# A change to a kernel

A Trainium2 kernel in raw Bass. Each change is traced through the code before it is run; then its result is given, and at the end why.

## The inputs

From the reference program:

~~~python
D_MODEL = 1024
BATCH = 1
SEQ = 512
DEPTH = 2
CTX_LEN = 256
GRID_W = 64
HEAD_DIM = 64
A_HEADS = 6
A_KV_HEADS = 2
B_HEADS = 6
B_KV_HEADS = 2
C_GROUPS = 4
C_GROUP_DIM = 64
A_Q = A_HEADS * HEAD_DIM
A_KV = A_KV_HEADS * HEAD_DIM
B_Q = B_HEADS * HEAD_DIM
B_KV = B_KV_HEADS * HEAD_DIM
C_WIDTH = C_GROUPS * C_GROUP_DIM
MIX_WIDTH = A_Q + B_Q + C_WIDTH
D_IN = A_Q + 2 * A_KV + B_Q + 2 * B_KV + C_WIDTH
WINDOW = 128
BLOCK = 128
D_FF = 2816
ROPE_THETA = 10000.0
NORM_EPS = 1e-6
N_MOD = 9
NEG_INF = -1e30
kernel_name = "hybrid_window_axial_fourier_macaron_dit"
_drawn_inputs = setup_inputs
def setup_inputs(seed: int = 0) -> dict:
    key = jax.random.key(seed)
    ks = jax.random.split(key, 24)
    f32 = jnp.float32
    nrm = lambda k, shape, s: jax.random.normal(k, shape, f32) * s
    gain = lambda k, shape: 1.0 + 0.02 * jax.random.normal(k, shape, f32)
    D, L = DEPTH, D_MODEL
    return {
        'x': nrm(ks[0], (BATCH, SEQ, D_MODEL), 1.0),
        'c': nrm(ks[1], (BATCH, D_MODEL), 1.0),
        'ctx': nrm(ks[2], (BATCH, CTX_LEN, D_MODEL), 1.0),
        'c_ctx': nrm(ks[3], (D_MODEL,), 1.0),
        'w_ada': nrm(ks[4], (D, L, N_MOD * L), 0.5 * L ** -0.5),
        'b_ada': nrm(ks[5], (D, N_MOD * L), 0.01),
        'g_ffn1': gain(ks[6], (D, L)),
        'g_mix': gain(ks[7], (D, L)),
        'g_ffn2': gain(ks[8], (D, L)),
        'w_in': nrm(ks[9], (D, L, D_IN), L ** -0.5),
        'g_qn': gain(ks[10], (D, HEAD_DIM)),
        'g_kn': gain(ks[11], (D, HEAD_DIM)),
        'sink': nrm(ks[12], (D, A_HEADS), 0.5),
        'w_four': nrm(ks[13], (D, C_GROUPS, C_GROUP_DIM, C_GROUP_DIM), C_GROUP_DIM ** -0.5),
        'w_out': nrm(ks[14], (D, MIX_WIDTH, L), MIX_WIDTH ** -0.5),
        'w1_gate': nrm(ks[15], (D, L, D_FF), L ** -0.5),
        'w1_up': nrm(ks[16], (D, L, D_FF), L ** -0.5),
        'w1_down': nrm(ks[17], (D, D_FF, L), D_FF ** -0.5),
        'w2_gate': nrm(ks[18], (D, L, D_FF), L ** -0.5),
        'w2_up': nrm(ks[19], (D, L, D_FF), L ** -0.5),
        'w2_down': nrm(ks[20], (D, D_FF, L), D_FF ** -0.5),
        'g_final': gain(ks[21], (L,)),
    }
def setup_inputs(seed=0):
    import zlib
    import numpy as np
    out = dict(_drawn_inputs(seed))
    spreads = {}
    factors = {'ctx': 2.857,
     'b_ada': 5.073,
     'g_ffn1': 8.0,
     'g_mix': 8.0,
     'g_ffn2': 8.0,
     'g_qn': 8.0,
     'g_kn': 8.0,
     'sink': 8.0,
     'g_final': 2.748}
    for name, (base, spread) in spreads.items():
        noise = np.random.default_rng([zlib.crc32(name.encode()), seed]).standard_normal(out[name].shape)
        drawn = base * np.exp(spread * noise) if base else spread * noise
        out[name] = __import__('jax').numpy.asarray(drawn.astype(out[name].dtype))
    for name, factor in factors.items():
        out[name] = (out[name] * factor).astype(out[name].dtype)
    return out
~~~

## The kernel

This version passes the check below. Parts that the changes do not touch are left out, as marked.

~~~python
from contextlib import ExitStack
import numpy as np
import concourse.bass as bass
from concourse import mybir
F32 = mybir.dt.float32
F32R = mybir.dt.float32r
BF16 = mybir.dt.bfloat16
ALU = mybir.AluOpType
ACT = mybir.ActivationFunctionType
AX = mybir.AxisListType
P = 128
D_MODEL, SEQ, CTX, DEPTH, D_FF = 1024, 512, 256, 2, 2816
GRID_W, HD, N_MOD = 64, 64, 9
NORM_EPS, NEG_INF, ROPE_THETA = 1e-6, -1e30, 10000.0
TOK = SEQ + CTX
KD = D_MODEL // P
NF = D_FF // P
GROUPS = 2
GF = NF // GROUPS
W_IN_TILES, W_OUT_TILES = 12, 8
# ... lines 21 to 33 stand in the diff
def w_in_width(layer, j):
    return TOK if layer < DEPTH - 1 or j in (VA, VB, KA, KB) else SEQ
# ... lines 36 to 41 left out
class Plan:
    def __init__(self):
# ... lines 44 to 47 left out
        for layer in range(DEPTH):
            last = layer == DEPTH - 1
            for kind in ("ffn1", "mix", "ffn2"):
# ... lines 51 to 57 left out
                    s["tiles"] = score_tiles(layer)
                    for i in range(len(s["tiles"])):
                        self.release.append(("exp_done", scores + i + 1))
                    scores += len(s["tiles"])
# ... lines 62 to 65 left out
                    r += W_IN_TILES + len(s["tiles"]) + W_OUT_TILES
                else:
                    for g in range(GROUPS):
                        for f in range(GF):
                            self.release.append(("silu_done", pairs + 1))
                            self.release.append(("prod_done", pairs + 1))
                            pairs += 1
                        for d in range(KD):
                            self.release.append(("resid_done", resid + 1))
# ... lines 75 to 101 stand in the diff
def turned_from(i, nb):
    return (i % 2) * (3 * SEQ - nb * P)
def key_blocks(branch, q):
# ... lines 105 to 111 stand in the diff
    ctx = ExitStack()
    with ctx:
        sem_of = {}
        def sem(name):
            sem_of[name] = ctx.enter_context(nc.semaphore(name))
            return sem_of[name]
        at = [nc.sbuf_base + 31 & ~31]
        def sb(name, shape, dt=F32, offset=None):
            size = int(np.prod(shape[1:])) * (2 if dt == BF16 else 4)
            if offset is None:
                offset = at[0]
                at[0] += size + 31 & ~31
            return nc.alloc_sbuf_tensor_at(name, shape, dt, offset=offset)
# ... lines 125 to 132 left out
        ident = sb("ident", [P, P])
# ... lines 134 to 136 left out
        modv = sb("modv", [P, 2, DEPTH * MODC])
        bias_ada = sb("bias_ada", [P, DEPTH * MODC])
        gain = sb("gain", [P, DEPTH * 3, KD])
        gain_final = sb("gain_final", [P, KD])
        qkg = sb("qkg", [P, DEPTH * 2])
        sinks = sb("sinks", [P, DEPTH * 6])
# ... lines 143 to 149 stand in the diff
        row_sum = sb("row_sum", [P, 4])
# ... lines 151 to 153 left out
        head_rms = sb("head_rms", [P, 12])
# ... lines 155 to 161 stand in the diff
        al = sb("al", [P, GF, TOK], F32R, work + 33792)
# ... lines 163 to 176 stand in the diff
        roped = sb("roped", [P, 2, TOK], F32, work + 24576)
        rot = sb("rot", [P, 2, SEQ], F32, work + 30720)
        ucos = sb("ucos", [P, 2, SEQ], F32, work + 34816)
        rope_tab = sb("rope_tab", [P, 2, SEQ], F32, work + 38912)
# ... lines 181 to 198 left out
        row = ctx.enter_context(nc.psum_tensor("row", [P, 1536], F32))
        side = row[:, 0:1024]
        bank = [ctx.enter_context(nc.psum_tensor("bank0", [P, 512], F32)), row[:, 1024:1536]]
# ... lines 202 to 206 left out
        whi_ready, wlo_ready, mm_done = sem("whi_ready"), sem("wlo_ready"), sem("mm_done")
# ... lines 208 to 217 stand in the diff
        resid_done, sq_done, acc_done, ssq_ready = sem("resid_done"), sem("sq_done"), sem("acc_done"), sem("ssq_ready")
# ... lines 219 to 262 left out
        def _(sp):
            sp.dma_start(cond[:], c_cols).then_inc(const_loaded, 16)
            sp.dma_start(bias_ada[:], b_ada).then_inc(const_loaded, 16)
            def load_w(t, slot, src, nk):
# ... lines 267 to 288 stand in the diff
            load_w(0, 0, w_gu[0, 0, 0], KD)
            load_w(1, 1, w_gu[0, 0, 1], KD)
            sp.dma_start(h[:, :, SEQ:TOK], ctx_t).then_inc(ctx_loaded, 16)
            for dst, src in ((gain, gains), (gain_final, g_final), (qkg, qk_gain), (sinks, sink), (chan, dft_chan)):
                sp.dma_start(dst[:], src).then_inc(more_loaded, 16)
            for s in stages:
                layer, n = s["layer"], s["n"]
                if s["kind"] == "mix":
# ... lines 297 to 300 left out
                    sp.wait_ge(x_ready, X_STEPS * (n + 1))
                    sp.dma_start(rope_tab[:], rope).then_inc(tab_loaded, 16)
                    sp.wait_ge(wf_zeroed, layer + 1)
# ... lines 304 to 311 left out
                    def load_stack(z):
                        branch, kv, slot = z // 2, z % 2, z % 2
                        first = (QA if branch == 0 else QB)[0]
# ... lines 315 to 321 left out
                        for half in range(2):
                            part = slice(half * HD, half * HD + HD)
# ... lines 324 to 345 left out
                for x in range(2 if n == 0 else 0, FFN_TILES):
                    g, y = divmod(x, 2 * GF + KD)
                    if y < 2 * GF:
# ... lines 349 to 355 stand in the diff
                for d in range(KD):
                    sp.wait_ge(out_ready, KD * p + d + 1)
                    sp.dma_start(out[:, d, a:b], h[:, d, a:b]).then_inc(out_stored, 16)
            sp.wait_ge(out_stored, 16 * 2 * KD)
        @block.gpsimd
        def _(pool):
            pool.memset(ones[:], 1.0).then_inc(consts_ready, 1)
            pool.memset(head_sel[:], 0.0).then_inc(consts_ready, 1)
            pool.memset(ident[:], 0.0).then_inc(consts_ready, 1)
# ... lines 365 to 368 left out
            pool.memset(head_sel[0:HD, 0:1], 1.0).then_inc(consts_ready, 1)
            pool.wait_ge(consts_ready, 7)
            pool.memset(head_sel[HD:P, 1:2], 1.0).then_inc(consts_ready, 1)
            pool.wait_ge(consts_ready, 8)
            for m in (ident, ident_b):
                pool.affine_select(out=m[:], in_=m[:], compare_op=ALU.not_equal, fill=1.0, base=0,
                                   pattern=[[-1, P]], channel_multiplier=1).then_inc(consts_ready, 1)
            pool.affine_select(out=band_mask[:, 0], in_=band_mask[:, 0], compare_op=ALU.is_ge, fill=NEG_INF,
# ... lines 377 to 395 stand in the diff
                        pool.wait_ge(sq_done, SQ_STEPS * (n - 1) + d + 1 + 2 * p)
                        if d == 0:
                            pool.wait_ge(ssq_ready, 2 * n)
                            pool.tensor_copy(acc[:, a:b], sq[:, 0, a:b]).then_inc(acc_done, 1)
# ... lines 400 to 407 stand in the diff
                pool.wait_ge(sq_first[1], d + 1)
                pool.wait_ge(acc_first[1], d - 1)
                pool.tensor_tensor(acc[:, SEQ:TOK], acc[:, SEQ:TOK], sq_ctx[:, d], ALU.add).then_inc(acc_first[1], 1)
            for s in stages:
                layer, n, ow = s["layer"], s["n"], s["out_width"]
                if s["kind"] == "mix":
# ... lines 414 to 426 left out
                    def split_out(k, issued):
                        pool.wait_ge(scaled_pool, (s["scores"] + issued) // 3 * 2 + max(0, issued % 3 - 1))
                        b, kv, q, g = s["tiles"][3 * k]
                        tr = s["scores"] // 3 + k
                        here, cols = slice(kv * HD, kv * HD + HD), slice(q * P, (q + 1) * P)
# ... lines 432 to 437 left out
                        pool.tensor_tensor(xl[here, 3 * b:3 * b + 3, cols], o,
                                           xh[here, 3 * b:3 * b + 3, cols].bitcast(F32), ALU.subtract).then_inc(olo_done, 1)
                    for i, (b, kv, q, g) in enumerate(s["tiles"]):
# ... lines 441 to 445 left out
                        pool.tensor_scalar(prob[:, i % P_RING, lo:TOK], prob[:, i % P_RING, lo:TOK], row_inv[:, i % 8:i % 8 + 1], None,
                                           ALU.mult).then_inc(scaled_pool, 1)
# ... lines 448 to 450 left out
                    for k in range(len(s["tiles"]) // 3 - 3, len(s["tiles"]) // 3):
                        split_out(k, len(s["tiles"]))
# ... lines 453 to 463 stand in the diff
            act.preload_act_table(ACT.Sqrt)
            def round_qk(q):
# ... lines 466 to 469 left out
                act.activation(qkh[:, q % 2, 0:width], roped[:, q % 2, 0:width], ACT.Copy).then_inc(qhi_done, 1)
            def head_std(j):
# ... lines 472 to 475 left out
                act.activation(head_rms[:, 0:n_], side[:, 0:n_], ACT.Sqrt, bias=eps[:], scale=1.0 / HD).then_inc(bstd_done, 1)
# ... lines 477 to 483 left out
            for j in range(W_IN_TILES):
                tt = t + j
# ... lines 486 to 512 left out
        def act_fourier(act, layer, between):
# ... lines 514 to 516 left out
            for c in range(2):
# ... lines 518 to 522 left out
                act.activation(fodd[:, c, 0:wo], odd[:, 0:wo], ACT.Copy).then_inc(fodd_done, 1)
                if c == 0:
                    round_fourier(act, layer, 0)
        def round_fourier(act, layer, c):
            wd = w_in_width(layer, UF[0])
            act.wait_ge(fsum_done, 2 * layer + c + 1)
            act.activation(xh[:, 6 + c, 0:wd], fsum[:, c, 0:wd], ACT.Copy).then_inc(fhi_done, 1)
        @block.scalar
        def _(act):
            def split_hi(t, slot, nk):
                act.wait_ge(w_loaded[slot], 16 * (t // 2 + 1))
# ... lines 534 to 559 stand in the diff
                act.activation(sq[:, d % 2, a:b], h[:, d, a:b], ACT.Square).then_inc(sq_done, 1)
            def std(n, width, p):
                a, b, o, _ = halves(width)[p]
                act.wait_ge(ssq_ready, 2 * n + p + 1)
                act.activation(rms[:, a // P:b // P], side[:, o:o + (b - a) // P], ACT.Sqrt, bias=eps[:],
                               scale=1.0 / D_MODEL).then_inc(std_done, 1)
# ... lines 566 to 573 left out
            def norm(n, width, layer, stage, resid=None):
# ... lines 575 to 593 left out
                for p, (a, b, _, c) in enumerate(halves(width)):
                    for d in range(KD):
# ... lines 596 to 602 left out
                        col = MODC * layer + 3 * KD * stage + d
# ... lines 604 to 628 stand in the diff
                    act.wait_ge(acc_first[0], d - 1)
                act.activation(sq[:, d % 2, 0:SEQ], h[:, d, 0:SEQ], ACT.Square).then_inc(sq_first[0], 1)
                if d == HALF + 1:
# ... lines 632 to 646 left out
            for s in stages:
                layer, n, width, ow = s["layer"], s["n"], s["width"], s["out_width"]
                t = s["t"]
                if s["kind"] == "mix":
                    act_w_in(act, s, split_hi)
                    tiles = s["tiles"]
                    for i in range(len(tiles) + LAG + 6):
# ... lines 654 to 677 left out
                        if i < len(tiles):
# ... lines 679 to 687 left out
                            act.activation(prob[:, i % P_RING, lo:TOK], ring[(s["r"] + W_IN_TILES + i) % 2][:, lo:TOK], ACT.Exp,
                                           bias=neg_max[:, i % 4:i % 4 + 1],
                                           accum_out=row_sum[:, i % 4:i % 4 + 1]).then_inc(exp_done, 1)
                    act.preload_act_table(ACT.Sqrt)
                    for d in range(W_OUT_TILES):
                        tt = t + W_IN_TILES + d + 1
                        if 0 < d < KD - 1:
                            split_hi(tt, tt % 2, NK[tt])
                        square_after(s, 0, n, d, ow)
                    norm(n + 1, stages[n + 1]["width"], layer, 2, s["resid"])
# ... lines 698 to 736 stand in the diff
                    nx = stages[n + 1]
# ... lines 738 to 815 left out
        def dve_attention(dve, s, split_lo):
            layer, tiles = s["layer"], s["tiles"]
            for i in range(len(tiles) + LAG + 6):
# ... lines 819 to 843 left out
                if 0 <= j < len(tiles):
# ... lines 845 to 849 left out
                    part = slice(g * P, (g + 1) * P)
                    dve.tensor_tensor(ptl[:, j // 3 % 2, 0:nb, part], row[:, c0:c0 + nb * P].rearrange("p (n q) -> p n q", q=P),
                                      pth[:, j // 3 % 2, 0:nb, part].bitcast(F32), ALU.subtract).then_inc(pt_ready, 1)
                k = i - LAG - 5
                if k >= 0 and k % 3 == 0 and k // 3 < len(tiles) // 3:
# ... lines 855 to 860 left out
                    dve.tensor_tensor(osum[here, k // 3 % 2], bank[0][here, 0:3 * P], corr[here, k // 3 % 2],
                                      ALU.add).then_inc(osum_done, 1)
        @block.vector
        def _(dve):
            def split_lo(t, slot, nk):
# ... lines 866 to 908 stand in the diff
                for c in range(2):
                    dve.tensor_scalar(vec_gate[:, c], modv[:, c, col + 2 * KD:col + 3 * KD], 1.0 if stage == 1 else 0.5, None,
                                      ALU.mult).then_inc(gate_ready, 1)
# ... lines 912 to 915 left out
                dve.reciprocal(rms_inv[:, a // P:b // P], rms[:, a // P:b // P]).then_inc(inv_done, 1)
# ... lines 917 to 925 stand in the diff
                    dve.wait_ge(vec_ready, 2 * (n + 1))
# ... lines 927 to 933 left out
                if layer is None:
                    late_residual(before, KD - 1)
                    invert(n, width, 1)
                    for p, (a, b, o, _) in enumerate(halves(width)):
                        dve.wait_ge(rstd_spread[p], n + 1)
                        for d in range(KD):
                            dve.scalar_tensor_tensor(out=h[:, d, a:b], in0=h[:, d, a:b], scalar=gain_final[:, d:d + 1],
                                                     in1=side[:, o:o + b - a], op0=ALU.mult, op1=ALU.mult).then_inc(out_ready, 1)
# ... lines 942 to 971 left out
            def early_residual(n, d, slot, width):
                a, b, o, c = halves(width)[0]
                dve.wait_ge(part_done, 2 * n + d - WHOLE + 1)
                dve.scalar_tensor_tensor(out=h[:, d, a:b], in0=ring[slot][:, o:o + b - a], scalar=vec_gate[:, c, d:d + 1],
                                         in1=h[:, d, a:b], op0=ALU.mult, op1=ALU.add).then_inc(part_resid, 1)
            def late_residual(before, d):
# ... lines 978 to 980 left out
                dve.scalar_tensor_tensor(out=h[:, d, a:b], in0=ring[(r0 + d) % 2][:, o:o + b - a], scalar=vec_gate[:, c, d:d + 1],
                                         in1=h[:, d, a:b], op0=ALU.mult, op1=ALU.add).then_inc(resid_done, 1)
            def sum_first(d):
# ... lines 984 to 986 left out
                else:
                    dve.wait_ge(acc_first[0], d)
# ... lines 989 to 1004 stand in the diff
                dve.tensor_tensor(modv[:, c, 0:FIRST_UNITS * UC], ring[1][:, 0:2 * FIRST_UNITS * UC].rearrange("p (m c) -> p c m", c=2)[:, c],
                                  bias_ada[:, 0:FIRST_UNITS * UC], ALU.add).then_inc(first_ready, 1)
            split_lo(0, 0, NK[0])
            norm(0, TOK, 0, 0)
            for s in stages:
                layer, n, width, ow = s["layer"], s["n"], s["width"], s["out_width"]
                t = s["t"]
                if s["kind"] == "mix":
# ... lines 1013 to 1016 left out
                    for d in range(W_OUT_TILES):
                        tt = t + W_IN_TILES + d
                        if 0 < d < KD - 1:
                            split_lo(tt + 1, (tt + 1) % 2, NK[tt + 1])
                        if d < WHOLE:
                            residual(tt + 1, d, (r_out + d) % 2, ow)
                        else:
                            early_residual(n, d, (r_out + d) % 2, ow)
                    norm(n + 1, stages[n + 1]["width"], layer, 2, (t + W_IN_TILES, r_out, ow))
# ... lines 1026 to 1063 stand in the diff
                    norm(n + 1, nx["width"], nx["layer"], 1 if nx["kind"] == "mix" else 0, (t - KD, 0, ow))
                else:
                    norm(n + 1, SEQ, None, None, (t - KD, 0, ow))
        def pe_mixer(pe, s, product, product_pair, last_products):
            layer, n, t, r, tiles = s["layer"], s["n"], s["t"], s["r"], s["tiles"]
# ... lines 1069 to 1246 left out
        def _(pe):
# ... lines 1248 to 1264 left out
            def last_products(n, tt, r, nk, xs_hi, xs_lo, width, at):
                first, second = halves(width)
# ... lines 1267 to 1280 left out
            def product_pair(n, tt, r, width):
                first, second = halves(width)
# ... lines 1283 to 1319 left out
            def spread_rstd(n, width, p):
                a, b, o, _ = halves(width)[p]
                pe.wait_ge(rwide[p], n + 1)
# ... lines 1323 to 1338 stand in the diff
                pe.wait_ge(ada_row_read, u + 1)
                for m in range(UC):
                    o = 2 * (UC * u + m)
                    last = pe.transpose(ring[1][:, o:o + 2], ada_rows[:, u % 2, m * P:(m + 1) * P], ident[0:2, 0:2])
                last.then_inc(first_turned, 1)
            for u in range(FIRST_UNITS):
                pe.wait_ge(ada_first_loaded[u], 16)
                if u >= 2:
                    pe.wait_ge(ada_row_read, u - 1)
                for k in range(KD):
# ... lines 1349 to 1360 stand in the diff
                layer, n, width, ow = s["layer"], s["n"], s["width"], s["out_width"]
# ... lines 1362 to 1365 left out
                def one(tt, slot):
                    pe.wait_ge(wlo_ready, tt + 1)
                    product(ring[slot], slot, KD, xh, xl, width)
                for g in range(GROUPS):
                    if g == 0:
                        product_pair(n, t, r, width)
                    else:
                        slot_free(pe, r)
# ... lines 1374 to 1385 stand in the diff
                    def down(tt, slot):
                        pe.wait_ge(wlo_ready, tt + 1)
                        product(ring[slot], slot, GF, ah, al, width,
                                k_wait=lambda k: pe.wait_ge(alo_done, a0 + max(k + 1, GF - 2)) if k == 0 or k >= GF - 2 else None)
# ... lines 1390 to 1396 stand in the diff
                    r += KD
                if n + 1 == len(stages):
                    sum_chunks(n + 1, ow, 1)
# ... lines 1400 to 1405 left out
    tiles = [run(b_k)] + pairs(b_q) + [run(a_k)] + pairs(a_q) + [run(a_v), run(b_v), run(u), run(u + P)]
# ... lines 1407 to 1433 left out
def kernel(**inputs):
# ... lines 1435 to 1439 left out
    tiles = lambda w, nt: c(w.reshape(DEPTH, -1, P, nt, P).transpose(0, 3, 2, 1, 4).reshape(DEPTH, nt, P, -1))
    gate_up = np.stack([np.stack([tiles(a[f"w{i}_gate"], NF), tiles(a[f"w{i}_up"], NF)], 2) for i in (1, 2)], 1)
    down = np.stack([a[f"w{i}_down"].reshape(DEPTH, GROUPS, GF, P, KD, P).transpose(0, 1, 4, 3, 2, 5) for i in (1, 2)], 1)
    rope, chan, lat, ctx = shape_constants()
    arrays = {
# ... lines 1445 to 1451 stand in the diff
        "qk_gain": c(np.tile(np.stack([a["g_qn"], a["g_kn"]], 1).reshape(DEPTH * 2, HD), (1, 2)).T),
        "sink": c(np.broadcast_to(a["sink"].reshape(1, -1), (P, DEPTH * 6))),
        "w_in": tiles(a["w_in"][:, :, columns_of_w_in()], W_IN_TILES),
        "w_four": a["w_four"],
        "w_out": tiles(a["w_out"][:, rows_of_w_out(), :], W_OUT_TILES),
# ... lines 1457 to 1463 left out
    build(nc, out=out, **args)
    result = run_bass_kernel_spmd(nc, [arrays], core_ids=[0]).results[0]["out"]
    return c(result.transpose(2, 1, 0).reshape(1, SEQ, D_MODEL))
~~~

## The check

Each version is built for the chip and then run in the instruction-level simulator with its race detector on. The run must end, and the outputs must be finite and agree with the reference within bounds. A version can fail by a data race, a semaphore race, a deadlock, NaN or inf, wrong values, a read of memory that it has not written, or a refusal by the build. The simulator fills memory that was never written with NaN and refuses most reads of bytes that still belong to an earlier tile.

## Change 1, to the kernel above

~~~diff
--- before.py
+++ after.py
@@ -21,13 +21,13 @@
 FFN_TILES = 2 * NF + GROUPS * KD
 SCALE = float(HD) ** -0.5
 ADA_COLS = 384
-ADA_UNITS = N_MOD * D_MODEL // ADA_COLS
-UNITS_PER_STAGE = ADA_UNITS // 3
 FIRST_UNITS = 4
-EARLY = 4
 UC = ADA_COLS // P
+FIRST_TILES = FIRST_UNITS * UC
+EARLY = 2 * KD - FIRST_TILES
 HALF = KD // 2
 MODC = N_MOD * KD
+MOD_TILES = DEPTH * MODC
 KB, QB, KA, QA, VA, VB, UF = 0, (1, 2, 3), 4, (5, 6, 7), 8, 9, (10, 11)
 ROPED = 8
 P_RING, LAG = 4, 3
@@ -75,27 +75,27 @@
                             resid += 1
                     t += FFN_TILES
                     r += FFN_TILES
-        self.ada, self.ada_slots = {}, [(-1, 0, e) for e in range(EARLY)]
-        parts = 2 * (DEPTH * ADA_UNITS - FIRST_UNITS)
+        self.ada, self.ada_after, where = {}, {}, {}
+        nxt, turn = FIRST_TILES + EARLY, 0
         for n in (0, 2, 3):
             for g in range(GROUPS):
                 for slot in range(GF + KD):
                     edge = (g, slot) == (0, 0) or g == GROUPS - 1 and slot >= GF + (3 if n == 0 else 0)
-                    if not edge and len(self.ada_slots) < parts:
-                        self.ada[n, g, slot] = len(self.ada_slots)
-                        self.ada_slots.append((n, g, slot))
-        assert len(self.ada_slots) == parts
-        self.ada_turns = {}
-        for v, (n, g, slot) in enumerate(self.ada_slots):
-            if n >= 0 and v % 2 == 1:
-                self.ada_turns[(n, g, slot + 1) if slot + 1 < GF + KD else (n, g + 1, 0)] = v
-        self.ada_after = {}
-        for v, (n, g, slot) in list(enumerate(self.ada_slots))[EARLY:]:
-            at = g * (GF + KD) + slot - 2
-            g, slot = divmod(at, GF + KD)
-            x = 2 if at < 0 else g * (2 * GF + KD) + (2 * slot + 4 if slot < GF else GF + slot + 3)
-            assert (n, x) not in self.ada_after
-            self.ada_after[n, x] = v
+                    if not edge:
+                        self.ada[n, g, slot] = list(range(nxt, min(nxt + 1 + turn % 2, MOD_TILES)))
+                        where.update({i: (n, g, slot) for i in self.ada[n, g, slot]})
+                        nxt += len(self.ada[n, g, slot])
+                        turn += 1
+            if n == 0:
+                assert nxt == MODC - KD
+        assert nxt == MOD_TILES
+        for i in range(FIRST_TILES + EARLY, MOD_TILES):
+            n, at = where[i][0], where.get(i - 2)
+            x = 2
+            if at is not None and (at[0], n) != (0, 2):
+                n, g, slot = at
+                x = g * (2 * GF + KD) + (2 * slot + 4 if slot < GF else GF + slot + 3)
+            self.ada_after.setdefault((n, x), []).append(i)
 def score_tiles(layer):
     blocks = 6 if layer < DEPTH - 1 else 4
     return [(b, kv, q, g) for b in range(2) for kv in range(2) for q in range(blocks) for g in range(3)]
@@ -105,7 +105,7 @@
     if q >= 4:
         return []
     return list(range(max(0, q - 1), min(3, q + 1) + 1)) if branch == 0 else [0, 1, 2, 3]
-def build(nc, x_t, ctx_t, c_cols, w_ada, b_ada, gains, g_final, qk_gain, sink, w_in, w_four, w_out,
+def build(nc, x_t, ctx_t, c_cols, c_rows, w_first, w_turned, b_ada, gains, g_final, qk_gain, sink, w_in, w_four, w_out,
           w_gu, w_down, rope, dft_chan, dft_lat, dft_ctx, out):
     plan = Plan()
     stages = plan.stages
@@ -143,7 +143,6 @@
         cond = sb("cond", [P, 2, KD])
         scond = sb("scond", [P, 2, KD])
         eps = sb("eps", [P, 1])
-        ada_sum = sb("ada_sum", [P, UC, 2])
         vec_scale = sb("vec_scale", [P, 2, KD])
         vec_gate = sb("vec_gate", [P, 2, KD])
         neg_max = sb("neg_max", [P, 4])
@@ -155,7 +154,6 @@
         head_inv = sb("head_inv", [P, 12])
         acc = sb("acc", [P, TOK])
         rstd = sb("rstd", [P, TOK])
-        ada_pack, ada_rest = rstd[:, 0:ADA_COLS], rstd[:, ADA_COLS:2 * ADA_COLS]
         work = at[0]
         room = nc.sbuf_usable_end - work
         ah = sb("ah", [P, GF, TOK], F32R, work)
@@ -163,14 +161,15 @@
         sil = sb("sil", [P, TOK], F32, work + 67584)
         atmp = sb("atmp", [P, TOK], F32, work + 70656)
         sq = sb("sq", [P, 2, TOK], F32, work + 67584)
-        ada_buf = sb("ada_buf", [P, KD, ADA_COLS], F32, work + 73728)
-        ada_acc = sb("ada_acc", [P, 2, ADA_COLS], F32, work + 86016)
-        ada_tmp = sb("ada_tmp", [P, 2, ADA_COLS], F32, work + 89088)
+        ada_tile = sb("ada_tile", [P, 2, D_MODEL], F32, work + 73728)
+        cond_row = sb("cond_row", [P, 2, D_MODEL], F32, work + 81920)
+        ada_prod = sb("ada_prod", [P, D_MODEL], BF16, work + 90112)
         assert room >= 92160, room
         ada_first = [sb(f"ada_first{i}", [P, KD, ADA_COLS], F32, work + 12288 * i) for i in range(4)]
         ada_rows = sb("ada_rows", [2, 2, ADA_COLS], F32, work + 61440)
         sq_ctx = sb("sq_ctx", [P, KD, CTX], F32, work)
         t1 = sb("t1", [P, 4, TOK], F32, work + 49152)
+        ada_early = sb("ada_early", [P, 2, D_MODEL], F32, work + 49152)
         v2 = sb("v2", [P, 2, 6, 2 * P], F32R, work)
         qkh = sb("qkh", [P, 2, TOK], F32R, work + 12288)
         qkl = sb("qkl", [P, 2, TOK], F32R, work + 18432)
@@ -208,10 +207,10 @@
         consts_ready = sem("consts_ready")
         cond_ready, qkg_ready = sem("cond_ready"), sem("qkg_ready")
         ada_first_loaded = [sem(f"ada_first_loaded{i}") for i in range(4)]
-        ada_loaded = [sem("ada_loaded_low"), sem("ada_loaded_high")]
-        ada_lat_done, ada_prod_done, ada_ctx_done = sem("ada_lat_done"), sem("ada_prod_done"), sem("ada_ctx_done")
-        ada_turned, ada_red_done, first_ready = sem("ada_turned"), sem("ada_red_done"), sem("first_ready")
-        ada_moved, ada_packed = sem("ada_moved"), sem("ada_packed")
+        ada_loaded = [sem("ada_loaded_even"), sem("ada_loaded_odd")]
+        early_loaded = [sem("early_loaded_even"), sem("early_loaded_odd")]
+        rows_loaded, rows_ready = sem("rows_loaded"), sem("rows_ready")
+        ada_done, ada_biased, first_ready = sem("ada_done"), sem("ada_biased"), sem("first_ready")
         ada_row_mm, ada_row_read, first_turned = sem("ada_row_mm"), sem("ada_row_read"), sem("first_turned")
         gate_ready = sem("gate_ready")
         silu_done, prod_done, ahi_done, alo_done = sem("silu_done"), sem("prod_done"), sem("ahi_done"), sem("alo_done")
@@ -267,22 +266,21 @@
                 if t >= 2:
                     sp.wait_ge(wlo_ready, t - 1)
                 sp.dma_start(raw[:, slot, 0:nk * P], src).then_inc(w_loaded[slot], 16)
-            def load_ada(v):
-                if v is None:
-                    return
-                ks = slice(v % 2 * HALF, v % 2 * HALF + HALF)
-                if v >= 2:
-                    sp.wait_ge(ada_lat_done, (v - 1) * HALF)
-                    sp.wait_ge(ada_prod_done, (v - 1) * HALF)
-                sp.dma_start(ada_buf[:, ks], w_ada[v // 2 + FIRST_UNITS][:, ks]).then_inc(ada_loaded[v % 2], 16)
+            def load_ada(i):
+                if i >= FIRST_TILES + 2:
+                    sp.wait_ge(ada_done, 2 * (i - FIRST_TILES - 1))
+                sp.dma_start(ada_tile[:, i % 2], w_turned[i - FIRST_TILES]).then_inc(ada_loaded[i % 2], 16)
+            def load_early(i):
+                sp.dma_start(ada_early[:, i % 2], w_turned[i - FIRST_TILES]).then_inc(early_loaded[i % 2], 16)
             def load_first(u):
-                sp.dma_start(ada_first[u][:], w_ada[u]).then_inc(ada_first_loaded[u], 16)
-            load_ada(0)
-            load_ada(1)
+                sp.dma_start(ada_first[u][:], w_first[u]).then_inc(ada_first_loaded[u], 16)
             load_first(0)
+            sp.dma_start(cond_row[:], c_rows).then_inc(rows_loaded, 16)
+            load_ada(FIRST_TILES)
+            load_ada(FIRST_TILES + 1)
             load_first(1)
-            load_ada(2)
-            load_ada(3)
+            load_early(FIRST_TILES + 2)
+            load_early(FIRST_TILES + 3)
             load_first(2)
             load_first(3)
             sp.dma_start(h[:, :, 0:SEQ], x_t).then_inc(x_loaded, 16)
@@ -349,7 +347,10 @@
                         load_w(s["t"] + x, y % 2, w_gu[j, g * GF + y // 2, y % 2], KD)
                     else:
                         load_w(s["t"] + x, y % 2, w_down[j, g, y - 2 * GF], GF)
-                    load_ada(plan.ada_after.get((n, x)))
+                    if (n, x) == (2, 2):
+                        sp.dma_start(cond_row[:], c_rows).then_inc(rows_loaded, 16)
+                    for i in plan.ada_after.get((n, x), []):
+                        load_ada(i)
             sp.wait_ge(stored[0], 32 * 4 * DEPTH)
             sp.wait_ge(stored[1], 32 * 4 * DEPTH)
             for p, (a, b, _, _) in enumerate(halves(SEQ)):
@@ -377,19 +378,6 @@
                                base=0, pattern=[[1, P]], channel_multiplier=-1)
             pool.affine_select(out=band_mask[:, 1], in_=band_mask[:, 1], compare_op=ALU.is_ge, fill=NEG_INF,
                                base=0, pattern=[[-1, P]], channel_multiplier=1).then_inc(consts_ready, 1)
-            def ada_ctx(v):
-                if v is None:
-                    return
-                u = v // 2
-                for k in range(max(1, v % 2 * HALF), v % 2 * HALF + HALF):
-                    pool.wait_ge(ada_prod_done, u * KD + k + 1)
-                    if k == 1:
-                        if u > 0:
-                            pool.wait_ge(ada_packed, 2 * u)
-                        pool.tensor_tensor(ada_acc[:, 1], ada_tmp[:, 0], ada_tmp[:, 1], ALU.add).then_inc(ada_ctx_done, 2)
-                    else:
-                        pool.wait_ge(ada_ctx_done, u * KD + k)
-                        pool.tensor_tensor(ada_acc[:, 1], ada_acc[:, 1], ada_tmp[:, k % 2], ALU.add).then_inc(ada_ctx_done, 1)
             def sum_squares(n, width, ds=range(KD - 1)):
                 for d in ds:
                     for p, (a, b) in enumerate([(0, width)] if d < WHOLE else [(a, b) for a, b, _, _ in halves(width)]):
@@ -400,8 +388,6 @@
                         else:
                             pool.wait_ge(acc_done, ACC_STEPS * (n - 1) + d)
                             pool.tensor_tensor(acc[:, a:b], acc[:, a:b], sq[:, d % 2, a:b], ALU.add).then_inc(acc_done, 1)
-            for v in range(EARLY):
-                ada_ctx(v)
             pool.wait_ge(sq_first[1], 2)
             pool.tensor_tensor(acc[:, SEQ:TOK], sq_ctx[:, 0], sq_ctx[:, 1], ALU.add).then_inc(acc_first[1], 1)
             for d in range(2, KD - 1):
@@ -453,11 +439,7 @@
                     pool.wait_ge(olo_done, (s["scores"] + len(s["tiles"])) // 3)
                     sum_squares(n + 1, ow)
                     continue
-                for g in range(GROUPS):
-                    for slot in range(GF + KD):
-                        ada_ctx(plan.ada.get((n, g, slot)))
-                        if g == GROUPS - 1 and GF <= slot < GF + KD - 1:
-                            sum_squares(n + 1, ow, [slot - GF])
+                sum_squares(n + 1, ow)
         def act_w_in(act, s, split_hi):
             layer, t = s["layer"], s["t"]
             e0, q0 = W_IN_TILES * layer, 8 * layer
@@ -534,26 +516,6 @@
                 if t >= 2:
                     act.wait_ge(mm_done, t - 1)
                 act.activation(whi[:, slot, 0:nk * P], raw[:, slot, 0:nk * P], ACT.Copy).then_inc(whi_ready, 1)
-            def ada_products(v, first, count):
-                if v is None:
-                    return
-                u = v // 2
-                if first == 0:
-                    act.wait_ge(ada_loaded[v % 2], (u + 1) * 16)
-                for k in range(v % 2 * HALF + first, v % 2 * HALF + first + count):
-                    if u * KD + k >= 2:
-                        act.wait_ge(ada_ctx_done, u * KD + (k - 1))
-                    act.activation(ada_tmp[:, k % 2], ada_buf[:, k], ACT.Copy, scale=scond[:, 1, k:k + 1]).then_inc(ada_prod_done, 1)
-            def ada_move(v):
-                if v is None:
-                    return
-                u = v // 2
-                act.wait_ge(ada_lat_done, (u + 1) * KD)
-                act.wait_ge(ada_ctx_done, (u + 1) * KD)
-                if u > 0:
-                    act.wait_ge(ada_packed, 2 * u)
-                act.activation(ada_rest[0:HD], ada_acc[HD:P, 0], ACT.Copy).then_inc(ada_moved, 1)
-                act.activation(ada_rest[HD:P], ada_acc[0:HD, 1], ACT.Copy).then_inc(ada_moved, 1)
             def square(n, d, a, b):
                 if d >= 2:
                     act.wait_ge(acc_done, ACC_STEPS * (n - 1) + d - 1)
@@ -604,25 +566,22 @@
                         act.activation(xh[:, d, a:b], t1[:, d % 4, a:b], ACT.Identity, bias=modv[:, c, col:col + 1]).then_inc(mod_done, 1)
                     if p == 0 and stage != 1:
                         act.preload_act_table(ACT.Silu)
+            def make_rows(times):
+                act.wait_ge(rows_loaded, 16 * times)
+                act.activation(cond_row[:], cond_row[:], ACT.Silu).then_inc(rows_ready, 1)
             act.preload_act_table(ACT.Silu)
             act.wait_ge(const_loaded, 16 * 2)
             act.activation(scond[:], cond[:], ACT.Silu).then_inc(cond_ready, 1)
+            make_rows(1)
             act.preload_act_table(ACT.Sqrt)
             def read_row(u):
                 act.wait_ge(ada_row_mm, u + 1)
                 if u >= 2:
                     act.wait_ge(first_turned, u - 1)
                 act.activation(ada_rows[:, u % 2], ring[0][0:2, u % 2 * SEQ:u % 2 * SEQ + ADA_COLS], ACT.Copy).then_inc(ada_row_read, 1)
-            act.wait_ge(cond_ready, 1)
-            ada_products(0, 0, HALF)
-            ada_products(1, 0, HALF)
             read_row(0)
-            ada_move(1)
-            ada_products(2, 0, HALF)
             read_row(1)
-            ada_products(3, 0, HALF)
             read_row(2)
-            ada_move(3)
             act.wait_ge(x_loaded, 16)
             for d in range(KD):
                 if d >= 2:
@@ -698,39 +657,33 @@
                     continue
                 for g in range(GROUPS):
                     p0 = s["pairs"] + g * GF
-                    def pair(tt, f, pi, nk_next, split=True, v=None, turn=None):
+                    def pair(tt, f, pi, nk_next, split=True):
                         if split:
                             split_hi(tt + 1, 1, KD)
                         else:
                             split_hi(tt + 2, 0, nk_next)
-                        ada_move(turn)
-                        ada_products(v, 0, HALF // 2)
                         act.wait_ge(mm_done, tt + 1)
                         if pi > 0:
                             act.wait_ge(prod_done, pi)
                         act.activation(sil[:, 0:width], ring[0][:, 0:width], ACT.Silu).then_inc(silu_done, 1)
                         if split:
                             split_hi(tt + 2, 0, nk_next)
-                        ada_products(v, HALF // 2, HALF // 2)
                         act.wait_ge(prod_done, pi + 1)
                         act.activation(ah[:, f, 0:width], atmp[:, 0:width], ACT.Copy).then_inc(ahi_done, 1)
                     act.preload_act_table(ACT.Silu)
                     for i in range(GF):
-                        pair(t + 2 * i, i, p0 + i, KD if i < GF - 1 else GF, split=i > 0 or g > 0,
-                             v=plan.ada.get((n, g, i)), turn=plan.ada_turns.get((n, g, i)))
+                        pair(t + 2 * i, i, p0 + i, KD if i < GF - 1 else GF, split=i > 0 or g > 0)
+                        if (n, g, i) == (2, 0, 0):
+                            make_rows(2)
                     t += 2 * GF
                     if g == 0:
                         for d in range(KD):
                             split_hi(t + d + 1, (d + 1) % 2, NK[t + d + 1])
-                            ada_move(plan.ada_turns.get((n, g, GF + d)))
-                            ada_products(plan.ada.get((n, g, GF + d)), 0, HALF)
                     else:
                         act.preload_act_table(ACT.Sqrt)
                         for d in range(KD):
                             if d < KD - 1:
                                 split_hi(t + d + 1, (d + 1) % 2, NK[t + d + 1])
-                            ada_move(plan.ada_turns.get((n, g, GF + d)))
-                            ada_products(plan.ada.get((n, g, GF + d)), 0, HALF)
                             square_after(s, KD, n, d, ow)
                     t += KD
                 if n + 1 < len(stages):
@@ -866,43 +819,28 @@
                 dve.wait_ge(whi_ready, t + 1)
                 dve.tensor_tensor(wlo[:, slot, 0:nk * P], raw[:, slot, 0:nk * P], whi[:, slot, 0:nk * P].bitcast(F32),
                                   ALU.subtract).then_inc(wlo_ready, 1)
-            def ada_lat(v, first, count):
-                if v is None:
-                    return
-                u = v // 2
-                if first == 0:
-                    dve.wait_ge(ada_loaded[v % 2], (u + 1) * 16)
-                for k in range(v % 2 * HALF + first, v % 2 * HALF + first + count):
-                    if k == 0:
-                        if u > 0:
-                            dve.wait_ge(ada_packed, 2 * u)
-                        dve.tensor_scalar(ada_acc[:, 0], ada_buf[:, 0], scond[:, 0, 0:1], None, ALU.mult).then_inc(ada_lat_done, 1)
-                    else:
-                        dve.wait_ge(ada_lat_done, u * KD + k)
-                        dve.scalar_tensor_tensor(out=ada_acc[:, 0], in0=ada_buf[:, k], scalar=scond[:, 0, k:k + 1],
-                                                 in1=ada_acc[:, 0], op0=ALU.mult, op1=ALU.add).then_inc(ada_lat_done, 1)
-            def ada_fold(v):
-                if v is None:
-                    return
-                u = v // 2
-                dve.wait_ge(ada_moved, 2 * u + 2)
-                if u > 0:
-                    dve.wait_ge(ada_turned, u)
-                for c, part in ((0, slice(0, HD)), (1, slice(HD, P))):
-                    dve.tensor_tensor(ada_pack[part], ada_acc[part, c], ada_rest[part], ALU.add).then_inc(ada_packed, 1)
-            def ada_read(v):
-                if v is None:
-                    return
-                u = v // 2
-                dve.wait_ge(ada_turned, u + 1)
-                dve.tensor_reduce(ada_sum[:], bank[0][:, 0:ADA_COLS].rearrange("p (m c k) -> p m c k", c=2, k=HD), AX.X,
-                                  ALU.add).then_inc(ada_red_done, 2)
-                dve.wait_ge(ada_red_done, u * 4 + 2)
-                cols = bass.ds((u + FIRST_UNITS) * UC, UC)
+            def ada_columns(i, tile):
+                if i > FIRST_TILES:
+                    dve.wait_ge(ada_done, 2 * (i - FIRST_TILES) - 1)
                 for c in range(2):
-                    dve.tensor_tensor(modv[:, c, cols], ada_sum[:, :, c], bias_ada[:, cols], ALU.add).then_inc(ada_red_done, 1)
+                    dve.scalar_tensor_tensor(out=ada_prod[:] if c == 0 else tile, in0=tile, scalar=1.0, in1=cond_row[:, c], op0=ALU.mult,
+                                             op1=ALU.mult, accum_out=modv[:, c, i:i + 1]).then_inc(ada_done, 1)
+            def ada_bias(a, b):
+                dve.wait_ge(ada_done, 2 * (b - FIRST_TILES))
+                dve.tensor_tensor(modv[:, :, a:b], modv[:, :, a:b],
+                                  bias_ada[:, a:b].rearrange("p (o n) -> p o n", o=1).broadcast_to([P, 2, b - a]), ALU.add).then_inc(ada_biased, 1)
+            def ada_slot(key, at):
+                tiles = plan.ada.get(key, [])
+                if at < len(tiles):
+                    i = tiles[at]
+                    if i == MODC - KD:
+                        dve.wait_ge(rows_ready, 2)
+                    dve.wait_ge(ada_loaded[i % 2], 16 * ((i - FIRST_TILES) // 2 + 1 - (1 if i >= FIRST_TILES + EARLY else 0)))
+                    ada_columns(i, ada_tile[:, i % 2])
+                    if i % KD == KD - 1:
+                        ada_bias(i - KD + 1, i + 1)
             def gates(n, layer, stage):
-                dve.wait_ge(ada_red_done, 4 * (ADA_UNITS * layer + UNITS_PER_STAGE * (stage + 1) - FIRST_UNITS))
+                dve.wait_ge(ada_biased, N_MOD * layer + 3 * stage + 2)
                 if n > 0:
                     dve.wait_ge(resid_done, stages[n]["resid"])
                 col = MODC * layer + 3 * KD * stage
@@ -917,9 +855,8 @@
             def norm(n, width, layer, stage, before=None):
                 if layer is not None:
                     col = MODC * layer + 3 * KD * stage
-                    units = -(-(col + 2 * KD) * P // ADA_COLS)
                     dve.wait_ge(first_ready, 2)
-                    dve.wait_ge(ada_red_done, 4 * (units - FIRST_UNITS))
+                    dve.wait_ge(ada_biased, N_MOD * layer + 3 * stage + 1)
                     for c in range(2):
                         dve.scalar_tensor_tensor(out=vec_scale[:, c], in0=modv[:, c, col + KD:col + 2 * KD], scalar=1.0,
                                                  in1=gain[:, 3 * layer + stage], op0=ALU.add, op1=ALU.mult).then_inc(vec_ready, 1)
@@ -989,16 +926,16 @@
                     dve.tensor_tensor(acc[:, 0:SEQ], acc[:, 0:SEQ], sq[:, d % 2, 0:SEQ], ALU.add).then_inc(acc_first[0], 1)
             dve.wait_ge(const_loaded, 16 * 2)
             dve.wait_ge(cond_ready, 1)
-            ada_lat(0, 0, HALF)
-            ada_lat(1, 0, HALF)
-            ada_fold(1)
-            ada_lat(2, 0, HALF)
-            ada_lat(3, 0, HALF)
-            ada_read(1)
-            ada_fold(3)
+            dve.wait_ge(rows_ready, 1)
+            for i in range(FIRST_TILES, FIRST_TILES + 2):
+                dve.wait_ge(ada_loaded[i % 2], 16)
+                ada_columns(i, ada_tile[:, i % 2])
+            for i in range(FIRST_TILES + 2, FIRST_TILES + EARLY):
+                dve.wait_ge(early_loaded[i % 2], 16)
+                ada_columns(i, ada_early[:, i % 2])
+            ada_bias(FIRST_TILES, FIRST_TILES + EARLY)
             for d in range(KD - 1):
                 sum_first(d)
-            ada_read(3)
             dve.wait_ge(more_loaded, 16 * 5)
             dve.wait_ge(first_turned, FIRST_UNITS)
             for c in range(2):
@@ -1026,38 +963,32 @@
                     continue
                 for g in range(GROUPS):
                     p0 = s["pairs"] + g * GF
-                    def pair(tt, f, pi, nk_next, split=True, v=None, turn=None):
+                    def pair(tt, f, pi, nk_next, split=True):
                         if split:
                             split_lo(tt + 1, 1, KD)
-                        ada_fold(turn)
-                        ada_lat(v, 0, HALF // 2)
+                        ada_slot((n, g, f), 0)
                         split_lo(tt + 2, 0, nk_next)
-                        ada_lat(v, HALF // 2, HALF // 2)
+                        ada_slot((n, g, f), 1)
                         dve.wait_ge(silu_done, pi + 1)
                         dve.wait_ge(mm_done, tt + 2)
                         dve.tensor_tensor(atmp[:, 0:width], sil[:, 0:width], ring[1][:, 0:width], ALU.mult).then_inc(prod_done, 1)
                         dve.wait_ge(ahi_done, pi + 1)
                         dve.tensor_tensor(al[:, f, 0:width], atmp[:, 0:width], ah[:, f, 0:width].bitcast(F32),
                                           ALU.subtract).then_inc(alo_done, 1)
-                        ada_read(turn)
                     for i in range(GF):
-                        pair(t + 2 * i, i, p0 + i, KD if i < GF - 1 else GF, split=i > 0 or g > 0,
-                             v=plan.ada.get((n, g, i)), turn=plan.ada_turns.get((n, g, i)))
+                        pair(t + 2 * i, i, p0 + i, KD if i < GF - 1 else GF, split=i > 0 or g > 0)
                     t += 2 * GF
                     if g == 0:
                         gates(n, layer, 0 if s["kind"] == "ffn1" else 2)
                     for d in range(KD):
                         if g < GROUPS - 1 or d < KD - 1:
                             split_lo(t + d + 1, (d + 1) % 2, NK[t + d + 1])
-                        v = plan.ada.get((n, g, GF + d))
-                        turn = plan.ada_turns.get((n, g, GF + d))
-                        ada_fold(turn)
-                        ada_lat(v, 0, HALF)
+                        ada_slot((n, g, GF + d), 0)
+                        ada_slot((n, g, GF + d), 1)
                         if g < GROUPS - 1 or d < WHOLE:
                             residual(t + d + 1, d, d % 2, width)
                         else:
                             early_residual(n, d, d % 2, width)
-                        ada_read(turn)
                     t += KD
                 if n + 1 < len(stages):
                     nx = stages[n + 1]
@@ -1323,16 +1254,6 @@
                 for i, m in enumerate(range(a // P, b // P)):
                     last = pe.transpose(side[:, o + i * P:o + (i + 1) * P], rstd[:, m * P:(m + 1) * P], ident[:])
                 last.then_inc(rstd_spread[p], 1)
-            def ada_turn(v):
-                if v is None:
-                    return
-                u = v // 2
-                pe.wait_ge(ada_packed, 2 * u + 2)
-                if u > 0:
-                    pe.wait_ge(ada_red_done, u * 4)
-                for m in range(UC):
-                    last = pe.transpose(bank[0][:, m * P:(m + 1) * P], ada_pack[:, m * P:(m + 1) * P], ident[:])
-                last.then_inc(ada_turned, 1)
             pe.wait_ge(cond_ready, 1)
             pe.wait_ge(consts_ready, CONSTS)
             def turn_first(u):
@@ -1349,12 +1270,9 @@
                     last = pe.matmul(ring[0][0:2, u % 2 * SEQ:u % 2 * SEQ + ADA_COLS], scond[:, :, k], ada_first[u][:, k], start=(k == 0),
                                      stop=(k == KD - 1))
                 last.then_inc(ada_row_mm, 1)
-                if u == 1:
-                    ada_turn(1)
                 if u >= 1:
                     turn_first(u - 1)
             turn_first(FIRST_UNITS - 1)
-            ada_turn(3)
             sum_chunks(0, TOK, 0)
             spread_rstd(0, TOK, 0)
             for s in stages:
@@ -1374,12 +1292,10 @@
                         slot_free(pe, r + 1)
                         one(t, 0)
                         one(t + 1, 1)
-                    ada_turn(plan.ada_turns.get((n, g, 0)))
                     for i in range(1, GF):
                         for u in range(2):
                             slot_free(pe, r + u + 2 * i)
                             one(t + u + 2 * i, u)
-                        ada_turn(plan.ada_turns.get((n, g, i)))
                     t += 2 * GF
                     r += 2 * GF
                     a0 = s["pairs"] + g * GF
@@ -1390,7 +1306,6 @@
                     for d in range(KD if g < GROUPS - 1 else WHOLE):
                         slot_free(pe, r + d)
                         down(t + d, d % 2)
-                        ada_turn(plan.ada_turns.get((n, g, GF + d)))
                     if g == GROUPS - 1:
                         last_products(n, t, r, GF, ah, al, ow, (5, 0))
                     t += KD
@@ -1445,7 +1360,9 @@
         "x_t": c(a["x"][0].reshape(SEQ, KD, P).transpose(2, 1, 0)),
         "ctx_t": c(a["ctx"][0].reshape(CTX, KD, P).transpose(2, 1, 0)),
         "c_cols": c(np.stack([by_feature(a["c"][0]), by_feature(a["c_ctx"])], 1)),
-        "w_ada": c(a["w_ada"].reshape(DEPTH, KD, P, ADA_UNITS, ADA_COLS).transpose(0, 3, 2, 1, 4).reshape(DEPTH * ADA_UNITS, P, KD, ADA_COLS)),
+        "c_rows": c(np.broadcast_to(np.stack([a["c"][0], a["c_ctx"]])[None], (P, 2, D_MODEL))),
+        "w_first": c(a["w_ada"][0, :, 0:FIRST_UNITS * ADA_COLS].reshape(KD, P, FIRST_UNITS, ADA_COLS).transpose(2, 1, 0, 3)),
+        "w_turned": c(a["w_ada"].transpose(0, 2, 1).reshape(MOD_TILES, P, D_MODEL)[FIRST_TILES:]),
         "b_ada": by_feature(a["b_ada"]),
         "gains": c(np.stack([a["g_ffn1"], a["g_mix"], a["g_ffn2"]], 1).reshape(DEPTH * 3, KD, P).transpose(2, 0, 1)),
         "g_final": by_feature(a["g_final"]),
~~~

### Trace

1. Hunks in order.
- Constants: `FIRST_TILES` = 4·3 = 12, `EARLY` = 16 − 12 = 4, `MOD_TILES` = 144.
- Plan: `ada` maps a slot to 1 or 2 tiles; `ada_after` maps (n, x) to loads.
- `build` gains `c_rows`, `w_first`, `w_turned`; `ada_sum`, `ada_pack`, `ada_rest` go.
- New SBUF: `ada_tile` at work+73728, `cond_row` at +81920, `ada_prod` (bf16) at +90112, `ada_early` at +49152.
- New semaphores `early_loaded`, `rows_loaded`, `rows_ready`, `ada_done`, `ada_biased`.
- SP: new `load_ada`, `load_early`, `cond_row` loads at the start and at (2, 2).
- Pool: `ada_ctx` removed, one `sum_squares` call per FFN stage.
- ACT: `ada_products`, `ada_move` removed, `make_rows` added.
- DVE: `ada_columns`, `ada_bias`, `ada_slot`; new counts in `gates` and `norm`.
- PE: `ada_turn` and its use of `bank[0]` removed.
- Host: three new arrays.

2. Space. `ada_tile` is 8192 B (73728 to 81920), `cond_row` 8192 B (to 90112), `ada_prod` 2048 B (to 92160), the asserted bound. The fixed region shrinks by `ada_sum`. `ada_early` covers 49152 to 57344, after `ada_first[3]` and below `ada_rows` at 61440, on the bytes of `t1`.

3. Plan asserts. Stage 0: g=0 has 18 free slots, g=1 has slots 0 to 13, 14 slots; 32 turns give 16·1 + 16·2 = 48 tiles, 16 + 48 = 64 = `MODC - KD`. Stage 2: 18 + 11 = 29 turns from turn 32, 15·1 + 14·2 = 43, reaching 107. Stage 3 starts at odd turn 61: 37 tiles need 25 of 29 turns, reaching 144. Both asserts hold.

4. Are the tiles ready when needed? `ada_biased` is 1 after tiles 12 to 15, and group k (tiles 8k to 8k+7) makes it k. `norm` waits 9·layer + 3·stage + 1, the scale group; `gates` waits +2, the gate group. `gates(0)` needs tile 23: slot (0,0,6), before the call. `norm(1)` needs 4 and the mix gates 5, both inside stage 0 (up to group 7). `gates(2)` needs 8, tile 71, early in stage 2. Stage 2 ends at tile 106, so 12 is reached; `norm(3)` needs 10, `gates(3)` 11; `norm(4)` needs 13, tile 111, in stage 3. No wait asks for a later tile of its own queue.

5. Load counts. Tile 12 and 13 bring `ada_loaded` to 16; 14 and 15 use `early_loaded`. Tile 16: (4//2 + 1 − 1)·16 = 32, the second even load. Tile 17: 32. Tile 143: (65 + 1 − 1)·16 = 1040, which is 1 + 64 odd loads. `load_ada(i)` waits `ada_done` ≥ 2(i − 13), both operations of tile i − 2, so each semaphore has one DMA in flight and the slot is free.

6. Deadlock on SP? Tile 16 and 17 load at (0, 2), needing 6 and 8, met in the prologue. Tile 18 has tile 16 in slot (0,0,1), x = 6: it follows `load_w(t+6)`, while DVE handles tile 16 after `split_lo(t+3)`. Tile 19 (slot 2, tile 17 in slot 2) has x = 8; DVE reaches it after `split_lo(t+6)`, and `load_w(t+8)` waits `wlo_ready` ≥ t+7, exactly that split. Down slot d gives x = 25 + d, whose `load_w` needs `split_lo(T+d+1)`, issued before `ada_slot`. The largest x in stage 0 is 30 + 11 + 13 + 3 = 57 < 60, and tiles 64, 65 go to (2, 2). Tiles 107, 108 load in stage 2 at x ≤ 54. Each wait is met by an earlier DVE instruction.

7. Rows. `make_rows(1)` waits `rows_loaded` ≥ 16 and DVE waits `rows_ready` ≥ 1. The reload at (2, 2) follows `load_w(s["t"] + 2)`, which waits `wlo_ready` ≥ t+1, a split issued after every stage 0 read of `cond_row`. The old `ada_buf` load sat at x = 2 for the same region from 73728; whether mixer buffers over 81920 to 92160 are finished by then rests on lines left out. `make_rows(2)` waits 32, runs after pair (2,0,0), and tile 64 waits `rows_ready` ≥ 2. Stage 3 follows stage 2 with no mixer between, so the rows survive.

8. Neighbours inside `ada_columns`. Operation c=0 reads `tile` and writes `ada_prod`; c=1 reads and overwrites `tile` with no wait. The Trainium skill, "PSUM — Partial Sum Buffer", states that the VectorE queue is strict FIFO; the Trainium skill, "VectorE: DVE Perf Modes", warns that a read after a write on the same engine needs a semaphore. This pair is a write after a read, both streaming in ascending order, so that warning does not apply; how the detector treats it the Trainium skill does not say. The next tile waits `ada_done` ≥ 2(i − 12) − 1, the c=0 of tile i − 1, which orders the two writes of `ada_prod`. `ada_bias` waits 2(b − 12), all accumulators. All SBUF inputs start at partition 0.

9. `ada_early` against `t1`. The last write is c=1 of tile 15; `ada_bias(12, 16)` waits 8 before `norm(0)`, whose writes of `t1` are in lines left out but follow `vec_ready`. The tiles are written by DMA under their own name before the read.

10. Columns of `modv`. The prologue add writes 0:12, `ada_bias` 12:16, disjoint. `ada_bias` reads `bias_ada` after `const_loaded` ≥ 32. ACT reads shift columns as bias after `t1`, which follows `vec_ready` and so the `ada_biased` wait. `ada_biased` has one producer.

11. Values. `w_turned[i − 12][p]` is column 128·i + p of the layer's `w_ada`; times silu(c) summed along the free axis gives `modv[p, c, i]`, the old layout. `ada_prod` is bf16 while `accum_out` is fp32; the Trainium skill, "VectorE: DVE Perf Modes", lists fp32 internal compute, so the rounding touches only the discarded product if the sum is taken before the cast, which is not stated. Rounded terms would give errors near 0.2 % of a term, averaging down. Whether the builder accepts this form or the `broadcast_to` operand is not visible.

12. Removed waits. ACT loses `wait_ge(cond_ready, 1)`, needed only for `scond` as scale; `read_row` keeps `ada_row_mm` and `first_turned`. PE loses `ada_packed` and `ada_red_done`, which guarded `bank[0]` and `rstd` aliases now gone. Pool's `sum_squares(n + 1, ow)` covers d = 0 to 6 in the same order with the same waits.

13. Forecast. Counts, slots and load placement agree on the first, middle and last trips, and no printed line gives a certain fault. The possible ones, in order: a builder refusal of the bf16 output with an accumulator, the unwaited in-place overwrite of `tile`, and the `cond_row` reload over mixer bytes. The riskiest new access is that reload, closed by `sp.wait_ge(wlo_ready, t - 1)` in the preceding `load_w`. The version is expected to pass.

Verdict before the run: it passes the check (chance of passing: 66 in 100).

### Result

The version passed the check. It also gave the right result on a Trainium2 chip.

## Why change 1 passed

A near version failed with a data race:

~~~text
RaceCondition: Single-core race (core 0)
WRITE(ada_prod_88) without proper synchronization with prior op WRITE(ada_prod_88) which is DVE instruction #1, but this WRITE is only synchronized with DVE instructions through #0.
[cut]
~~~

From that version to this one:

~~~diff
--- before.py
+++ after.py
@@ -821,7 +821,9 @@
                                   ALU.subtract).then_inc(wlo_ready, 1)
             def ada_columns(i, tile):
+                if i > FIRST_TILES:
+                    dve.wait_ge(ada_done, 2 * (i - FIRST_TILES) - 1)
                 for c in range(2):
-                    dve.scalar_tensor_tensor(out=ada_prod[:], in0=tile, scalar=1.0, in1=cond_row[:, c], op0=ALU.mult, op1=ALU.mult,
-                                             accum_out=modv[:, c, i:i + 1]).then_inc(ada_done, 1)
+                    dve.scalar_tensor_tensor(out=ada_prod[:] if c == 0 else tile, in0=tile, scalar=1.0, in1=cond_row[:, c], op0=ALU.mult,
+                                             op1=ALU.mult, accum_out=modv[:, c, i:i + 1]).then_inc(ada_done, 1)
             def ada_bias(a, b):
                 dve.wait_ge(ada_done, 2 * (b - FIRST_TILES))
~~~

The fragile place is `ada_columns`, where VectorE issues two accumulating products per tile, back to back. The near version sent both products to `ada_prod[:]` with no wait. The message names that pair of writes: `WRITE(ada_prod_88)` against a prior `WRITE(ada_prod_88)`, DVE instruction #1, with order established only through #0. These are likely c=0 and c=1 of tile 12. The deciding rule comes from the message: two VectorE instructions that write the same bytes need a wait or an explicit drain between them, and queue order is not accepted in its place.

This version closes both pairs. `out=ada_prod[:] if c == 0 else tile` gives c=1 another target, its own input. `dve.wait_ge(ada_done, 2 * (i - FIRST_TILES) - 1)` orders c=0 of tile i after c=0 of tile i − 1: tile 13 waits for 1, and tile 143 waits for 261. The overwritten slot is reloaded only after `sp.wait_ge(ada_done, 2 * (i - FIRST_TILES - 1))`, which is 6 for tile 16, so both operations of tile 12 are complete.

The remaining unwaited pair, c=0 reading `tile` and c=1 overwriting it, was not flagged, and the chip run gave the right result. Whether the near version's discarded writes would harm a chip is not run.

The trace in hindsight. The forecast was right. Step 8 decided it, with the second target for c=1 and the `ada_done` wait, though step 13 ranked the `cond_row` reload riskiest. Step 5 is true but incomplete in "`ada_done` ≥ 2(i − 13), both operations of tile i − 2" for tiles 16 and 17: their slots last held tiles 12 and 13 (done at 2 and 4), since 14 and 15 use `ada_early`; the waits 6 and 8 over-cover. Step 6 is false in two places, neither of which changes its conclusion. Tile 19 sits in slot 3, not slot 2, and tile 17, which its load waits for, is handled after `split_lo(t+5)`; the tile handled after `split_lo(t+6)` is tile 18, which the load of tile 20 at x = 8 waits for. The largest x used in stage 0 is 56 (tile 63, after tile 61 in slot (0,1,12)), not 57, because the successors of slot 13 go to (2, 2). Step 11's column 128·i + p holds for layer 0 only; for layer 1 it is 128·(i − 72) + p. Steps 7 and 9 rested on left-out lines, step 11 on unseen builder behaviour. The result settles the bf16 output with `accum_out`, the `broadcast_to` operand, the in-place overwrite and the reload: built, unflagged, right values.

To carry over. When a change adds back-to-back VectorE operations kept only for `accum_out`, check the discarded output too: each repeated write of that scratch buffer needs a wait that covers the previous write, an explicit drain, or a different target.
